# A change to a kernel

A Trainium2 kernel in raw Bass. Each change is traced through the code before it is run; then its result is given, and at the end why.

## The inputs

From the reference program:

~~~python
D_MODEL = 1024
BATCH = 1
SEQ = 512
DEPTH = 1
DEC_BATCH = 8
DEC_SEQ = 8
PAST_LEN = 4096
PAGE_SIZE = 128
RET_HEADS = 4
RET_DK = 128
RET_DV = 128
GLA_HEADS = 4
GLA_DK = 64
GLA_DV = 128
GLA_GATE_RANK = 16
GLA_GATE_NORM = 16.0
CHUNK = 64
ROPE_BASE = 10000.0
N_EXPERTS = 64
TOP_K = 8
N_GROUPS = 8
TOPK_GROUPS = 4
EXPERT_FF = 256
SHARED_FF = 256
ROUTED_SCALE = 2.5
MOE_BLOCK = 128
EPS = 1e-6
RET_QK_W = RET_HEADS * RET_DK
RET_V_W = RET_HEADS * RET_DV
GLA_QK_W = GLA_HEADS * GLA_DK
GLA_V_W = GLA_HEADS * GLA_DV
MIX_W = RET_V_W + GLA_V_W
IN_WIDTHS = (RET_QK_W, RET_QK_W, RET_V_W, RET_V_W,
             GLA_QK_W, GLA_QK_W, GLA_V_W, GLA_V_W, GLA_GATE_RANK)
IN_W = sum(IN_WIDTHS)
IN_SPLITS = tuple(int(s) for s in np.cumsum(IN_WIDTHS)[:-1])
kernel_name = "hybrid_retention_gla_moe_step"
_drawn_inputs = setup_inputs
def setup_inputs(seed: int = 0) -> dict:
    key = jax.random.key(seed)
    ks = jax.random.split(key, 32)
    f32 = jnp.float32
    def nrm(k, shape, scale):
        return jax.random.normal(k, shape, f32) * scale
    L = DEPTH
    D = D_MODEL
    return {
        "x_prompt": nrm(ks[0], (BATCH, SEQ, D), 1.0),
        "x_sample": nrm(ks[1], (DEC_BATCH, DEC_SEQ, D), 1.0),
        "state_ret": nrm(ks[2], (L, DEC_BATCH, RET_HEADS, RET_DK, RET_DV), 0.5),
        "state_gla": nrm(ks[3], (L, DEC_BATCH, GLA_HEADS, GLA_DK, GLA_DV), 1.0),
        "c_prompt": nrm(ks[4], (BATCH, D), 1.0),
        "c_sample": nrm(ks[5], (DEC_BATCH, D), 1.0),
        "w_ada": nrm(ks[6], (L, D, 6 * D), 0.2 * D ** -0.5),
        "b_ada": nrm(ks[7], (L, 6 * D), 0.02),
        "norm_pre_mix": 1.0 + nrm(ks[8], (L, D), 0.05),
        "norm_post_mix": 1.0 + nrm(ks[9], (L, D), 0.05),
        "norm_pre_ffn": 1.0 + nrm(ks[10], (L, D), 0.05),
        "norm_post_ffn": 1.0 + nrm(ks[11], (L, D), 0.05),
        "w_in": nrm(ks[12], (L, D, IN_W), D ** -0.5),
        "gla_gate_up": nrm(ks[13], (L, GLA_GATE_RANK, GLA_QK_W), GLA_GATE_RANK ** -0.5),
        "gla_gate_bias": nrm(ks[14], (L, GLA_QK_W), 0.1),
        "ret_norm_w": 1.0 + nrm(ks[15], (L, RET_HEADS, RET_DV), 0.05),
        "ret_norm_b": nrm(ks[16], (L, RET_HEADS, RET_DV), 0.02),
        "gla_norm_w": 1.0 + nrm(ks[17], (L, GLA_HEADS, GLA_DV), 0.05),
        "w_out": nrm(ks[18], (L, MIX_W, D), MIX_W ** -0.5),
        "w_router": nrm(ks[19], (L, D, N_EXPERTS), D ** -0.5),
        "router_bias": nrm(ks[20], (L, N_EXPERTS), 0.01),
        "w_exp_gate": nrm(ks[21], (L, N_EXPERTS, D, EXPERT_FF), D ** -0.5),
        "w_exp_up": nrm(ks[22], (L, N_EXPERTS, D, EXPERT_FF), D ** -0.5),
        "w_exp_down": nrm(ks[23], (L, N_EXPERTS, EXPERT_FF, D), EXPERT_FF ** -0.5),
        "w_sh_gate": nrm(ks[24], (L, D, SHARED_FF), D ** -0.5),
        "w_sh_up": nrm(ks[25], (L, D, SHARED_FF), D ** -0.5),
        "w_sh_down": nrm(ks[26], (L, SHARED_FF, D), SHARED_FF ** -0.5),
    }
def setup_inputs(seed=0):
    import zlib
    import numpy as np
    out = dict(_drawn_inputs(seed))
    spreads = {}
    factors = {'norm_post_mix': 6.328,
     'norm_pre_ffn': 2.808,
     'norm_post_ffn': 8.0,
     'ret_norm_w': 6.888,
     'ret_norm_b': 8.0,
     'gla_norm_w': 5.802}
    for name, (base, spread) in spreads.items():
        noise = np.random.default_rng([zlib.crc32(name.encode()), seed]).standard_normal(out[name].shape)
        drawn = base * np.exp(spread * noise) if base else spread * noise
        out[name] = jnp.asarray(drawn.astype(out[name].dtype))
    for name, factor in factors.items():
        out[name] = (out[name] * factor).astype(out[name].dtype)
    return out
~~~

## The kernel

This version passes the check below. Parts that the changes do not touch are left out, as marked.

~~~python
import concourse.bass as bass
from concourse import mybir
from concourse.alu_op_type import AluOpType as ALU
from contextlib import ExitStack
import numpy as np
F32 = mybir.dt.float32
F32R = mybir.dt.float32r
I32 = mybir.dt.int32
U32 = mybir.dt.uint32
ACT = mybir.ActivationFunctionType
AX = mybir.AxisListType
P = 128
D = 1024
KT = D // P
SEQ, SB, SS = 512, 8, 8
NS = SB * SS
N = SEQ + NS
PT = SEQ // P
NT = PT + 1
ROWS = [P] * PT + [NS]
H, DK, GK, DV, RANK = 4, 128, 64, 128, 16
HP = H // 2
CH = 64
NCH = SEQ // CH
RET_W, GK_W = H * DK, H * GK
C_RQ, C_RK, C_RV, C_RG = 0, RET_W, 2 * RET_W, 3 * RET_W
C_GQ = 4 * RET_W
C_GK = C_GQ + GK_W
C_GV = C_GK + GK_W
C_GG = C_GV + RET_W
C_GA = C_GG + RET_W
IN_W = C_GA + RANK
C_GO = C_GQ
E, G, TOPK, TOPG, FF = 64, 8, 8, 4, 256
FK = FF // P
EPS = 1e-6
SCALE = 2.5
PAST = 4096
NCOND = 1 + SB
GAMMA = [1.0 - 2.0 ** (-5.0 - h) for h in range(H)]
EMPTY = 8192.0
FAR = 1.0e6
T = 104
MAXC = -(-N // T)
MAX_BLOCKS = E + N * TOPK // T
MIN_BLOCKS = -(-N * TOPK // T)
ECOL = E + 1
U = 4
RING = 2
AHEAD = 4
GATHER_AHEAD = 3
_consts = {}
_width = 0
def _col(name, n):
    global _width
    _consts[name] = (_width, n)
    _width += n
for _n, _w in [("ident", P), ("ones", P), ("before", P), ("maskg", P), ("gmid", P), ("gcum", P), ("gend", P),
               ("gmid_s", NS), ("gcum_s", NS), ("gend_s", NS), ("maskg_s", NS), ("chunk", 2), ("chunk_s", SB),
               ("dret", H * SEQ), ("dret_s", H * NS), ("cos", NT * 64), ("sin", NT * 64), ("kpow", NT * H),
               ("qpow_s", H * NS), ("seq_cols", SB * NS), ("seq_rows", SB), ("selp", P), ("sels", NS),
               ("upto", E), ("count", P), ("tok", NT), ("tok8", NT)]:
    _col(_n, _w)
CONST_W = _width
MOD0 = CONST_W
PROJ0 = MOD0 + 6 * D
WORK0 = PROJ0 + NT * IN_W
HT0 = WORK0 + 10752
ST0 = HT0 + KT * N
ARENA_W = ST0 + 6 * D
RING_AT = [WORK0, ST0]
W_COLS = (2 * KT * FF, FK * D)
def _constants():
    a = np.zeros((P, CONST_W), np.float32)
    def put(name, v):
        v = np.asarray(v, np.float32)
        v = v.reshape(v.shape[0], -1)
        o, n = _consts[name]
        assert v.shape[1] == n, (name, v.shape, n)
        a[:v.shape[0], o:o + n] = v
# ... lines 81 to 84 left out
    def gates(size, chunk, suffix):
        j, t = np.arange(size)[:, None], np.arange(size)[None, :]
        same = j // chunk == t // chunk
        mid = t // chunk * chunk + chunk // 2 - 1
        cum = same & (j <= t)
        put("gcum" + suffix, cum / 16.0)
        put("gmid" + suffix, (cum.astype(float) - (same & (j <= mid))) / 16.0)
        put("gend" + suffix, (same & (j > t)) / 16.0)
        put("maskg" + suffix, cum)
        put("chunk" + suffix, (j // chunk == np.arange(size // chunk)[None, :]) / 16.0)
# ... lines 95 to 104 left out
    pos = np.concatenate([np.arange(SEQ), np.tile(PAST + np.arange(SS), SB), np.zeros(P - NS)]).astype(np.float32)
# ... lines 106 to 120 left out
    put("sels", (np.arange(NCOND)[:, None] == 1 + np.arange(NS)[None, :] // SS))
    put("upto", np.arange(E)[:, None] <= np.arange(E)[None, :])
    put("count", np.broadcast_to(i[None, :], (P, P)))
    tok = np.arange(NT)[None, :] * P + i[:, None]
    put("tok", tok - EMPTY)
    put("tok8", tok * TOPK - 1 - EMPTY)
    return a
def hybrid_step(nc, x_prompt, x_sample, state_ret, state_gla, c_prompt, c_sample, w_ada, b_ada, norm_pre_mix,
                norm_post_mix, norm_pre_ffn, norm_post_ffn, w_in, gla_gate_up, gla_gate_bias, ret_norm_w,
                ret_norm_b, gla_norm_w, w_out, w_router, router_bias, w_exp_gate, w_exp_up, w_exp_down, w_sh_gate,
                w_sh_up, w_sh_down, consts, y_prompt, y_sample, ret_p, gla_p, ret_s, gla_s, mod_rows, h2_rows, expert_rows):
    ctx = ExitStack()
    with ctx:
        def sb(name, shape, dt=F32):
            return ctx.enter_context(nc.sbuf_tensor(name, shape, dt))
        def sem(name):
            return ctx.enter_context(nc.semaphore(name))
        def over_arena(name, at, shape):
            with nc.sbuf_tensor(name + "_from", [P, at], F32), nc.sbuf_tensor(name, shape, F32R) as t:
                return t
        GW = 300
        NG = IN_W // GW
# ... lines 143 to 150 left out
        arena = ctx.enter_context(nc.sbuf_tensor("arena", [P, ARENA_W], F32))
        def region(at, *dims, rows=P, start=0):
            n = int(np.prod(dims))
            v = arena[start:start + rows, at:at + n]
            if len(dims) == 2:
                return v.rearrange("p (a b) -> p a b", a=dims[0])
            if len(dims) == 3:
                return v.rearrange("p (a b c) -> p a b c", a=dims[0], b=dims[1])
            if len(dims) == 4:
                return v.rearrange("p (a b c d) -> p a b c d", a=dims[0], b=dims[1], c=dims[2])
            return v
        def K(name, rows=P):
            o, n = _consts[name]
            return arena[0:rows, o:o + n]
# ... lines 165 to 177 left out
        ss = sb("ss", [P, 4, NT])
        rstd = sb("rstd", [P, 4, NT])
# ... lines 180 to 194 left out
        PR_OFF = [0, 512, 896, 1152]
# ... lines 196 to 216 left out
        shared = region(PROJ0 + 5 * D, NT, D)
        bcg2 = region(PROJ0 + 10 * D, 2, D)
# ... lines 219 to 228 left out
        def small(*dims, rows=P):
            at = small_at[0]
            small_at[0] += int(np.prod(dims))
            assert small_at[0] <= _consts["dret"][0] + H * SEQ
            return region(at, *dims, rows=rows)
# ... lines 234 to 250 left out
        y_rows = region(HT0, 2, D)
        sh_act = region(WORK0 + 6144, NT, FF)
        sh_silu = region(WORK0 + 6144 + NT * FF, 2, FF)
        sh_actT = region(WORK0 + 6144 + (NT + 2) * FF, NT, FK, P)
        info = sb("info", [P, 2, NT * 3])
        slot_info_kept = sb("slot_info_kept", [P, 3 * (MAX_BLOCKS + U)])
        token_idx = sb("token_idx", [P, U], I32)
        row_idx = sb("row_idx", [P, U], I32)
        slot_w = sb("slot_w", [P, U])
        y_buf = [region(WORK0, TOPK, D), region(HT0, TOPK, D)]
        out_buf = region(MOD0, 2, D)
        sq2 = region(MOD0 + 2 * D, D)
        ps = ctx.enter_context(nc.psum_tensor("ps", [P, 8, 512], F32))
        s_const = sem("consts_in")
        s_cond = sem("cond_in")
        s_rows = sem("rows_in")
        s_small = sem("small_in")
# ... lines 268 to 368 left out
        s_sye = sem("shared_ready")
# ... lines 370 to 389 left out
        s_ys = [sem(f"y_rows_out{b}") for b in range(U)]
        s_tick = sem("rows_scattered")
        s_free = sem("y_rows_free")
        s_wt = sem("slot_weight_and_row_ready")
        s_pulse = sem("gpsimd_pulse")
        s_sq = sem("head_squares_ready")
        s_rowtile = sem("row_tile_changed")
        s_hw = sem("head_weights_in")
        s_yb = [sem("y_again0"), sem("y_again1")]
        s_add = sem("combined")
        s_q3 = sem("ffn_square_sum")
        s_r3 = sem("ffn_rstd")
        s_fin = sem("out_ready")
        s_out = sem("outputs_stored")
        GS_BANK, GO_BANK = (5, 0), (7, 1)
        block = ctx.enter_context(nc.Block())
        def tok_rows(a_prompt, a_sample, t):
            return a_prompt[0, t * P:(t + 1) * P, :] if t < PT else a_sample.rearrange("b s d -> (b s) d")
        def last_turn(eng):
            return eng.value_load(tab[0:1, 3, 0:1], min_val=-(-MIN_BLOCKS // U) - 1, max_val=-(-MAX_BLOCKS // U) - 1)
        @block.sync
        def _(sp):
# ... lines 412 to 420 left out
            with sp.Fori(1, 6) as i:
                for b in range(2):
                    sp.wait_ge(s_mod, 2 * i + b - 1)
                    sp.dma_start(w_ada_buf[:, b], ada[:, :, bass.ds((2 * i + b) * 512, 512)]).then_inc(s_wada[b], 16)
            for t in range(2):
                sp.dma_start(x_buf[0:ROWS[t], t % 2], tok_rows(x_prompt, x_sample, t)).then_inc(s_x[t % 2], 16)
            sp.dma_start(gate_up[:, :], gla_gate_up[0]).then_inc(s_small, 16)
            sp.dma_start(gate_bias[:, :], gla_gate_bias[0:1, :].broadcast_to([P, GK_W])).then_inc(s_small, 16)
# ... lines 429 to 434 left out
            for n, at in enumerate((2, 3, 4, 5)):
                sp.dma_start(mod_rows[:, n * D:(n + 1) * D], mod[0:NCOND, at * D:(at + 1) * D]).then_inc(s_mst, 16)
            for t in range(2, NT):
                sp.wait_ge(s_h, t - 1)
                sp.dma_start(x_buf[0:ROWS[t], t % 2], tok_rows(x_prompt, x_sample, t)).then_inc(s_x[t % 2], 16)
            with sp.Fori(1, NG) as g:
                sp.wait_ge(s_wlo, g)
                sp.dma_start(w_in_buf, win[:, :, bass.ds(g * GW, GW)]).then_inc(s_win, 16)
            sp.wait_ge(s_pj, NG * NT)
            sp.dma_start(s0_ret, state_ret[0].rearrange("b h d v -> d b h v")).then_inc(s_st, 16)
# ... lines 445 to 451 left out
            sp.wait_ge(s_rste, 1)
            sp.dma_start(ret_p[0, 0].rearrange("h d v -> d h v"), ret_out).then_inc(s_out, 16)
            sp.wait_ge(s_rkve, 2 * H)
            sp.dma_start(ret_s[0].rearrange("b h d v -> d b h v"), s0_ret).then_inc(s_out, 16)
            sp.wait_ge(s_rso, H)
            sp.wait_ge(s_ro, H)
# ... lines 458 to 460 left out
            for h in range(H):
                sp.dma_start(gla_p[0, 0, h], s_gla[(h % 2) * GK:(h % 2 + 1) * GK, NCH, h // 2, :]).then_inc(s_out, 16)
            sp.wait_ge(s_gkve, 2 * H)
            for h in range(H):
                sp.dma_start(gla_s[0, :, h].rearrange("b d v -> d b v"),
                             s0_gla[(h % 2) * GK:(h % 2 + 1) * GK, :, h // 2, :]).then_inc(s_out, 16)
            sp.wait_ge(s_goe, NT)
            sp.wait_ge(s_out, 16 * (2 + 2 * H))
            sp.dma_start(w_out_buf, w_out[0].rearrange("(k p) n -> p k n", p=P)).then_inc(s_wout, 16)
            sp.dma_start(bc2[:, 0:3].rearrange("p c d -> p (c d)"), mod_rows[0:1, 0:3 * D].broadcast_to([P, 3 * D])).then_inc(s_bc2, 16)
# ... lines 471 to 473 left out
            for t in range(NT):
                if t >= 2:
                    sp.wait_ge(s_x1, t - 1)
                sp.dma_start(x_buf[0:ROWS[t], t % 2], tok_rows(x_prompt, x_sample, t)).then_inc(s_xr[t % 2], 16)
                if t == 2:
                    sp.dma_start(bcg2[:, 0], mod_rows[0:1, 3 * D:4 * D].broadcast_to([P, D])).then_inc(s_bcg, 16)
                    for b in range(SB):
                        sp.dma_start(bcg2[b * SS:(b + 1) * SS, 1],
                                     mod_rows[1 + b:2 + b, 3 * D:4 * D].broadcast_to([SS, D])).then_inc(s_bcg, 16)
            for t in range(NT):
                sp.wait_ge(s_h2, t + 1)
                sp.dma_start(h2_rows[t * P:t * P + ROWS[t], :], h2_buf[0:ROWS[t], t % 2]).then_inc(s_h2d[t % 2], 16)
            def load_block(j, b, wait):
                r = b % RING
                e = sp.value_load(tab[0:1, 2, bass.ds(j, 1)] if not isinstance(j, int) else tab[0:1, 2, j:j + 1],
                                  min_val=0, max_val=E - 1)
                if wait:
                    sp.wait_ge(s_gu, j - RING + 1)
                gate = w_exp_gate[0, bass.ds(e, 1)].rearrange("a (p k) f -> (a p) k f", k=KT)
                up = w_exp_up[0, bass.ds(e, 1)].rearrange("a (p k) f -> (a p) k f", k=KT)
                down = w_exp_down[0, bass.ds(e, 1)].rearrange("a (p k) d -> (a p) k d", k=FK)
                sp.dma_start(w_gu[r][:, 0], gate).then_inc(s_wgu[b], 16)
                sp.dma_start(w_gu[r][:, 1], up).then_inc(s_wgu[b], 16)
                if wait:
                    sp.wait_ge(s_dlo, j - RING + 1)
                sp.dma_start(w_dn[r], down).then_inc(s_wdn[b], 16)
            sp.wait_ge(s_tab, 1)
            sp.wait_ge(s_wo, NT)
            sp.wait_ge(s_h2, NT)
            for j in range(U):
                load_block(j, j, j >= RING)
            last = last_turn(sp)
            with sp.Fori(0, last) as i:
                for b in range(U):
                    load_block(i * U + (U + b), b, True)
            sp.wait_ge(s_y, last * U + U)
            sp.wait_ge(s_tick, 1)
            rows_by_tok = expert_rows.rearrange("(n k) d -> n k d", k=TOPK)
            for t in range(NT):
                if t >= 2:
                    sp.wait_ge(s_add, t - 1)
                sp.dma_start(y_buf[t % 2][0:ROWS[t]], rows_by_tok[t * P:t * P + ROWS[t]]).then_inc(s_yb[t % 2], 16)
                if t >= 1:
                    sp.wait_ge(s_fin, t)
                    sp.dma_start(tok_rows(y_prompt, y_sample, t - 1), out_buf[0:ROWS[t - 1], (t - 1) % 2]).then_inc(s_out, 16)
            sp.wait_ge(s_fin, NT)
            sp.dma_start(tok_rows(y_prompt, y_sample, NT - 1), out_buf[0:ROWS[NT - 1], (NT - 1) % 2]).then_inc(s_out, 16)
            sp.wait_ge(s_out, 16 * (2 + 2 * H + NT))
        @block.gpsimd
        def _(g):
            steps = [0]
            def step(ins):
                steps[0] += 1
                ins.then_inc(s_g, 1)
                g.wait_ge(s_g, steps[0])
            g.sem_inc(s_free, 2)
            step(g.memset(minus_half[:, :], -0.5))
            def inverse_root(out, total, cols, width, ready):
                step(g.tensor_scalar(out, total, 1.0 / width, EPS, ALU.mult, ALU.add))
                g.tensor_tensor(out, out, minus_half[0:out.shape[0], 0:cols], ALU.pow).then_inc(ready, 1)
            for t in range(NT):
                R = ROWS[t]
                g.wait_ge(s_ss, t + 1)
                inverse_root(rstd[0:R, 0, t:t + 1], ss[0:R, 0, t:t + 1], 1, D, s_rs)
            for t in range(NT):
                R = ROWS[t]
                g.wait_ge(s_nv, t + 1)
                inverse_root(head_rs[0:R, t], head_ss[0:R, t], 2 * H, DV, s_nr)
            for t in range(NT):
                R = ROWS[t]
                g.wait_ge(s_q1, t + 1)
                inverse_root(rstd[0:R, 1, t:t + 1], ss[0:R, 1, t:t + 1], 1, D, s_r1)
                g.wait_ge(s_q2, t + 1)
                inverse_root(rstd[0:R, 2, t:t + 1], ss[0:R, 2, t:t + 1], 1, D, s_r2)
            last_gather = g.to_reg(N - 1)
            last_scatter = g.to_reg(N * TOPK - 1)
            def gather(j, b, wait=True):
                g.wait_ge(s_idx, j + 1)
                if wait:
                    g.wait_ge(s_xt, j - 1)
                g.sem_inc(s_pulse, 1)
                g.indirect_dma_start(x_rows[0:T, b % 2], None, h2_rows[:, :],
                                     bass.IndirectOffsetOnAxis(token_idx[0:T, b:b + 1].bitcast(U32), 0),
                                     bounds_check=last_gather, oob_is_err=False).then_inc(s_xg[b % 2], 16)
            def scatter(j, b):
                g.wait_ge(s_ya, j + 2)
                g.wait_ge(s_yv, j + 2)
                g.sem_inc(s_pulse, 1)
                g.indirect_dma_start(expert_rows[:, :], bass.IndirectOffsetOnAxis(row_idx[0:T, b:b + 1].bitcast(U32), 0),
                                     y_rows[0:T, b % 2], None, bounds_check=last_scatter,
                                     oob_is_err=False).then_inc(s_ys[b], 16)
            g.wait_ge(s_sye, NT)
            step(g.memset(x_rows, 0.0))
            g.wait_ge(s_h2, NT)
            g.wait_ge(s_h2d[0], 48)
            g.wait_ge(s_h2d[1], 32)
            g.wait_ge(s_tab, 1)
            for j in range(GATHER_AHEAD):
                gather(j, j, j >= 2)
            def turn(i, is_last):
                for b in range(U):
                    if not is_last or b + GATHER_AHEAD < U:
                        gather(i * U + (b + GATHER_AHEAD), (b + GATHER_AHEAD) % U)
                    scatter(i * U + b, b)
                    g.wait_ge(s_ys[b], 16 * i + 16)
                    g.sem_inc(s_free, 1)
            last = last_turn(g)
            with g.Fori(0, last) as i:
                turn(i, False)
            turn(last, True)
            g.sem_inc(s_tick, 1)
            for t in range(NT):
                R = ROWS[t]
                g.wait_ge(s_q3, t + 1)
                inverse_root(rstd[0:R, 3, t:t + 1], ss[0:R, 3, t:t + 1], 1, D, s_r3)
        @block.scalar
        def _(a):
            steps = [0]
            def step(ins):
                steps[0] += 1
                ins.then_inc(s_a, 1)
                a.wait_ge(s_a, steps[0])
            def high_part(g, b):
                a.wait_ge(s_win, 16 * g + 16)
                if not (isinstance(g, int) and g < 2):
                    a.wait_ge(s_pj, g * NT - NT)
                a.activation(w_hi[b][:, :, :], w_in_buf, ACT.Copy).then_inc(s_whi, 1)
# ... lines 601 to 604 left out
            for n in range(4):
                a.wait_ge(s_bc, n + 1)
                R = P if n < 2 else NS
                a.activation(bc1[0:R, n].rearrange("p (c n) -> p c n", c=2), ps[0:R, 2 * n:2 * n + 2], ACT.Copy).then_inc(s_bc_ev, 1)
            for t in range(NT):
                R = ROWS[t]
                a.wait_ge(s_x[t % 2], 16 * (t // 2 + 1))
                if t:
                    a.wait_ge(s_ss, t)
                a.activation(square_junk[0:R], x_buf[0:R, t % 2], ACT.Square, accum_out=ss[0:R, 0, t:t + 1]).then_inc(s_ss, 1)
                if t == 0:
                    a.wait_ge(s_mst, 64)
# ... lines 617 to 623 left out
            def projected(g):
                for t in range(NT):
                    a.wait_ge(s_pj, g * NT + (t + 1))
                    a.activation(proj[0:ROWS[t], t, bass.ds(g * GW, GW)], ps[0:ROWS[t], t, 0:GW],
                                 ACT.Copy).then_inc(s_pj_ev, 1)
# ... lines 629 to 636 left out
            for t in range(NT):
                R = ROWS[t]
# ... lines 639 to 660 left out
            for t in range(NT):
                R = ROWS[t]
# ... lines 663 to 672 left out
            for t in range(NT):
                R = ROWS[t]
# ... lines 675 to 688 left out
            for t in range(NT):
                R = ROWS[t]
                step(a.activation(proj[0:R, t, C_RG:C_RG + RET_W], proj[0:R, t, C_RG:C_RG + RET_W], ACT.Silu))
                a.activation(proj[0:R, t, C_GG:C_GG + RET_W], proj[0:R, t, C_GG:C_GG + RET_W], ACT.Silu).then_inc(s_ng, 1)
            for t in range(NT):
                R = ROWS[t]
                a.wait_ge(s_nq, t + 1)
                step(a.activation(proj[0:R, t, C_RK:C_RK + RET_W], proj[0:R, t, C_RQ:C_RQ + RET_W], ACT.Square))
                a.activation(proj[0:R, t, C_RV:C_RV + RET_W], proj[0:R, t, C_GO:C_GO + RET_W], ACT.Square).then_inc(s_sq, 1)
            for t in range(NT):
                R = ROWS[t]
# ... lines 700 to 704 left out
            for t in range(NT):
                R = ROWS[t]
                a.wait_ge(s_wo, t + 1)
                a.activation(sq_junk2[0:R].rearrange("p (c n) -> p c n", c=2), ps[0:R, 2 * (t % 2):2 * (t % 2) + 2],
                             ACT.Square, accum_out=ss[0:R, 1, t:t + 1]).then_inc(s_q1, 1)
                a.wait_ge(s_q1, t + 1)
                a.wait_ge(s_x1, t + 1)
                a.activation(sq_junk2[0:R], x1[0:R, t], ACT.Square, accum_out=ss[0:R, 2, t:t + 1]).then_inc(s_q2, 1)
                a.wait_ge(s_q2, t + 1)
                for half in range(2):
# ... lines 715 to 718 left out
            for t in range(NT):
                R = ROWS[t]
                a.wait_ge(s_lg, t + 1)
                a.activation(scores[0:R, t], ps[0:R, 6 + t % 2, 0:E], ACT.Sigmoid).then_inc(s_sig, 1)
            for t in range(NT):
                R = ROWS[t]
# ... lines 725 to 728 left out
            for t in range(NT):
                R = ROWS[t]
# ... lines 731 to 733 left out
            for t in range(NT):
                R = ROWS[t]
                a.wait_ge(s_sy, t + 1)
                a.activation(shared[0:R, t].rearrange("p (c n) -> p c n", c=2), ps[0:R, 4 + 2 * (t % 2):6 + 2 * (t % 2)],
                             ACT.Copy).then_inc(s_sye, 1)
            def silu(j, b):
                a.wait_ge(s_gu, j + 1)
                a.activation(silu_g[0:T, b % 2], ps[0:T, b % 2, 0:FF], ACT.Silu).then_inc(s_si, 1)
            def x_low(j, b):
                a.wait_ge(s_xt, j + 1)
                a.activation(xT[:, b % 2, 0:4, :], ps[:, 4, 0:4 * T].rearrange("p (k r) -> p k r", k=4), ACT.Copy).then_inc(s_xta, 1)
            def down_high(j, b, turns):
                a.wait_ge(s_wdn[b % U], 16 * turns)
                if not (isinstance(j, int) and j < 1):
                    a.wait_ge(s_y, j)
                a.activation(down_hi[:, :, :], w_dn[b % RING], ACT.Copy).then_inc(s_dhi, 1)
            a.wait_ge(s_tab, 1)
            a.wait_ge(s_sye, NT)
            for j in range(2):
                x_low(j, j)
# ... lines 754 to 756 left out
            def turn(i, is_last):
                for b in range(U):
                    if not is_last or b + 1 < U:
                        silu(i * U + (b + 1), b + 1)
                    if not is_last or b + 2 < U:
                        x_low(i * U + (b + 2), b + 2)
                    a.wait_ge(s_y, i * U + (b + 1))
                    a.wait_ge(s_wt, i * (2 * U) + (2 * b + 2))
                    a.wait_ge(s_free, i * U + (b + 1))
                    a.activation(y_rows[0:T, b % 2, 0:512], ps[0:T, 2], ACT.Copy, scale=slot_w[0:T, b:b + 1]).then_inc(s_ya, 1)
                    if not is_last or b + 1 < U:
                        down_high(i * U + (b + 1), b + 1, i + ((b + 1) // U + 1))
            last = last_turn(a)
            with a.Fori(0, last) as i:
                turn(i, False)
            turn(last, True)
            for t in range(NT):
                R = ROWS[t]
                a.wait_ge(s_add, t + 1)
                a.activation(sq2[0:R], y_buf[t % 2][0:R, 0], ACT.Square, accum_out=ss[0:R, 3, t:t + 1]).then_inc(s_q3, 1)
                a.wait_ge(s_q3, t + 1)
        @block.vector
        def _(v):
            steps = [0]
            def step(ins):
                steps[0] += 1
                ins.then_inc(s_v, 1)
                v.wait_ge(s_v, steps[0])
            def mark(ins, s, k):
                ins.then_inc(s, 1)
                v.wait_ge(s, k)
            def hT_low_part(t):
                R = ROWS[t]
                for half in range(2):
                    v.wait_ge(s_hT, 2 * t + half + 1)
                    at = (slice(None), slice(4 * half, 4 * half + 4), slice(t * P, t * P + R))
                    v.tensor_tensor(hT_lo[at], ps[:, (2 * t + half) % 4].rearrange("p (k r) -> p k r", k=4)[:, :, 0:R],
                                    hT_hi[at].bitcast(F32), ALU.subtract).then_inc(s_hTl, 1)
            def low_part(g, b):
                v.wait_ge(s_whi, g + 1)
                v.tensor_tensor(w_lo[b][:, :, :], w_in_buf, w_hi[b][:, :, :].bitcast(F32), ALU.subtract).then_inc(s_wlo, 1)
# ... lines 798 to 802 left out
            with v.Fori(0, 6) as i:
                for b in range(2):
                    v.wait_ge(s_mod, 2 * i + b + 1)
                    v.tensor_tensor(mod[0:NCOND, bass.ds((2 * i + b) * 512, 512)], ps[0:NCOND, b],
                                    ada_bias[:, bass.ds((2 * i + b) * 512, 512)], ALU.add).then_inc(s_mod_ev, 1)
            v.wait_ge(s_mod_ev, 2 + 12)
            for at, n, one in ((1, 0, 1.0), (2, 1, 0.0), (4, 2, 1.0), (5, 3, 0.0)):
# ... lines 810 to 812 left out
            for t in range(NT):
                R = ROWS[t]
                if t == 0:
                    v.wait_ge(s_bc_ev, 4)
                A, S = (0, 1) if t < PT else (2, 3)
# ... lines 818 to 831 left out
            def rotate(t):
                R = ROWS[t]
                qk = proj[0:R, t, 0:2 * RET_W].rearrange("p (h c d) -> p h c d", h=2 * H, c=2)
                lo, hi = qk[:, :, 0], qk[:, :, 1]
                c = K("cos", R)[:, t * 64:(t + 1) * 64].unsqueeze(1).broadcast_to([R, 2 * H, 64])
                s = K("sin", R)[:, t * 64:(t + 1) * 64].unsqueeze(1).broadcast_to([R, 2 * H, 64])
                r4 = [rot[0:R, n].rearrange("p (h d) -> p h d", h=2 * H) for n in range(4)]
                for n, (x, f) in enumerate(((lo, c), (hi, s), (lo, s), (hi, c))):
                    step(v.tensor_tensor(r4[n], x, f, ALU.mult))
                step(v.tensor_tensor(lo, r4[0], r4[1], ALU.subtract))
                mark(v.tensor_tensor(hi, r4[2], r4[3], ALU.add), s_rot, t + 1)
# ... lines 843 to 853 left out
            for t in range(NT):
                R = ROWS[t]
# ... lines 856 to 901 left out
            for t in range(NT):
                R = ROWS[t]
# ... lines 904 to 911 left out
            for t in range(NT):
                R = ROWS[t]
# ... lines 914 to 921 left out
            for t in range(NT):
                R = ROWS[t]
# ... lines 924 to 968 left out
            for t in range(NT):
                R = ROWS[t]
                v.wait_ge(s_sq, t + 1)
                mark(v.tensor_reduce(head_ss[0:R, t], proj[0:R, t, C_RK:C_RK + 2 * RET_W].rearrange("p (h v) -> p h v", h=2 * H), AX.X, ALU.add), s_nv, t + 1)
            for t in range(NT):
                R = ROWS[t]
# ... lines 975 to 992 left out
            for t in range(NT):
                R = ROWS[t]
# ... lines 995 to 1011 left out
            for t in range(NT):
                R = ROWS[t]
# ... lines 1014 to 1036 left out
                step(v.tensor_scalar(inf[:, :, 0], tk, 0.0, K("tok", R)[:, t:t + 1], ALU.mult, ALU.add))
                step(v.tensor_tensor_scan(sel2[0:R], tk, zeros[0:R], 0.0, ALU.add, ALU.add))
                mark(v.tensor_scalar(inf[:, :, 1], sel2[0:R], K("tok8", R)[:, t:t + 1], None, ALU.add), s_tk, t + 1)
# ... lines 1040 to 1062 left out
            mark(v.tensor_scalar(in_reach[:, :], K("count", E), blocks_e[:, 2:3], None, ALU.is_ge), s_rch, 1)
# ... lines 1064 to 1066 left out
            step(v.tensor_tensor(c_row, K("count", 1), ps[0:1, 3, P:2 * P], ALU.subtract))
# ... lines 1068 to 1073 left out
            step(v.tensor_scalar(n_row, K("count", 1), float(U), rowf[:, 3, 0:1], ALU.mult, ALU.is_lt))
# ... lines 1075 to 1077 left out
            def slots(j, b):
                col = v.value_load(tab[0:1, 0, bass.ds(j, 1)] if not isinstance(j, int) else tab[0:1, 0, j:j + 1],
                                   min_val=0, max_val=(MAXC * ECOL - 1) * NT)
                e = v.value_load(tab[0:1, 1, bass.ds(j, 1)] if not isinstance(j, int) else tab[0:1, 1, j:j + 1],
                                 min_val=0, max_val=E * NT * 3)
                v.tensor_copy(info[:, b % 2], info_tab[:, bass.ds(e, NT * 3)]).then_inc(s_oh, 1)
                v.tensor_tensor(onehot[:, b % 2], K("count")[:, 0:T].unsqueeze(1).broadcast_to([P, NT, T]),
                                pos_tab[:, bass.ds(col, NT)].unsqueeze(2).broadcast_to([P, NT, T]),
                                ALU.is_equal).then_inc(s_oh, 1)
            def slot_info(j, b):
                v.wait_ge(s_info, j + 1)
                at = 3 * j if isinstance(j, int) else j * 3
                v.tensor_copy(slot_info_kept[0:T, bass.ds(at, 3)], ps[0:T, 7, 0:3]).then_inc(s_kept, 1)
                v.tensor_scalar(token_idx[0:T, b:b + 1], ps[0:T, 7, 0:1], EMPTY, None, ALU.add).then_inc(s_idx, 1)
            def row_and_weight(j, b):
                v.wait_ge(s_kept, j + 1)
                at = 3 * j if isinstance(j, int) else j * 3
                v.tensor_copy(slot_w[0:T, b:b + 1], slot_info_kept[0:T, bass.ds(at + 2, 1)]).then_inc(s_wt, 1)
                v.tensor_scalar(row_idx[0:T, b:b + 1], slot_info_kept[0:T, bass.ds(at + 1, 1)], EMPTY, None,
                                ALU.add).then_inc(s_wt, 1)
            def act(j, b):
                v.wait_ge(s_si, j + 1)
                v.tensor_tensor(act_rows[0:T, b % 2].rearrange("q (k p) -> q k p", k=FK),
                                silu_g[0:T, b % 2].rearrange("q (p k) -> q k p", k=FK),
                                ps[0:T, b % 2, FF:2 * FF].rearrange("q (p k) -> q k p", k=FK), ALU.mult).then_inc(s_act, 1)
            def act_T(j, b):
                v.wait_ge(s_at, j + 1)
                raw = ps[:, 6, 0:FK * T].rearrange("p (k r) -> p k r", k=FK)
                v.tensor_copy(actT_hi[:, b % 2], raw).then_inc(s_ate, 1)
                v.wait_ge(s_ate, j * 2 + 1)
                v.tensor_tensor(actT_lo[:, b % 2], raw, actT_hi[:, b % 2].bitcast(F32), ALU.subtract).then_inc(s_ate, 1)
            def down_low(j, b):
                v.wait_ge(s_dhi, j + 1)
                v.tensor_tensor(down_lo[:, :, :], w_dn[b % RING], down_hi[:, :, :].bitcast(F32), ALU.subtract).then_inc(s_dlo, 1)
            def x_high(j, b):
                v.wait_ge(s_xt, j + 1)
                v.tensor_copy(xT[:, b % 2, 4:8, :], ps[:, 5, 0:4 * T].rearrange("p (k r) -> p k r", k=4)).then_inc(s_xtv, 1)
            v.wait_ge(s_sye, NT)
            v.wait_ge(s_h2d[0], 48)
            v.wait_ge(s_h2d[1], 32)
# ... lines 1118 to 1126 left out
            def turn(i, is_last):
                for b in range(U):
                    if not is_last or b + 1 < U:
                        act(i * U + (b + 1), b + 1)
                    if not is_last or b + 2 < U:
                        x_high(i * U + (b + 2), b + 2)
                    if not is_last or b + AHEAD < U:
                        slots(i * U + (b + AHEAD), b + AHEAD)
                    v.wait_ge(s_y, i * U + (b + 1))
                    v.wait_ge(s_wt, i * (2 * U) + (2 * b + 2))
                    v.wait_ge(s_free, i * U + (b + 1))
                    v.tensor_scalar(y_rows[0:T, b % 2, 512:1024], ps[0:T, 3], slot_w[0:T, b:b + 1], None, ALU.mult).then_inc(s_yv, 1)
                    if not is_last or b + 1 < U:
                        act_T(i * U + (b + 1), b + 1)
                        row_and_weight(i * U + (b + 1), (b + 1) % U)
                        down_low(i * U + (b + 1), b + 1)
                    if not is_last or b + AHEAD < U:
                        slot_info(i * U + (b + AHEAD), (b + AHEAD) % U)
            last = last_turn(v)
            with v.Fori(0, last) as i:
                turn(i, False)
            turn(last, True)
            v.wait_ge(s_bcg, 16 * (1 + SB))
            for t in range(NT):
                R = ROWS[t]
                o = t // PT
                v.wait_ge(s_yb[t % 2], 16 * (t // 2 + 1))
                y = y_buf[t % 2][0:R]
                step(v.tensor_tensor(y[:, 0:4], y[:, 0:4], y[:, 4:8], ALU.add))
                step(v.tensor_tensor(y[:, 0:2], y[:, 0:2], y[:, 2:4], ALU.add))
                step(v.tensor_tensor(y[:, 0], y[:, 0], y[:, 1], ALU.add))
                mark(v.tensor_tensor(y[:, 0], y[:, 0], shared[0:R, t], ALU.add), s_add, t + 1)
                v.wait_ge(s_r3, t + 1)
                if t >= 2:
                    v.wait_ge(s_out, 16 * (2 + 2 * H + t - 1))
                ob = out_buf[0:R, t % 2]
                step(v.scalar_tensor_tensor(out=ob, in0=y[:, 0], scalar=rstd[0:R, 3, t:t + 1], in1=bcg2[0:R, o],
                                            op0=ALU.mult, op1=ALU.mult))
                mark(v.tensor_tensor(ob, ob, x1[0:R, t], ALU.add), s_fin, t + 1)
        @block.tensor
        def _(pe):
            pe.wait_ge(s_const, 16)
            pe.wait_ge(s_silu, 1)
# ... lines 1170 to 1181 left out
            def broadcast(col, sample, bank):
                sel_rows = K("sels", NCOND) if sample else K("selp", NCOND)
                R = NS if sample else P
                for half in range(2):
                    o = pe.matmul(ps[0:R, bank + half], sel_rows, mod[0:NCOND, col * D + half * 512:col * D + half * 512 + 512],
                                  start=True, stop=True)
                o.then_inc(s_bc, 1)
# ... lines 1189 to 1191 left out
            def transpose_rows(src, t, banks, done, free, ahead, base=0):
                R = ROWS[t]
                for half in range(2):
                    n = 2 * t + half
                    if n >= ahead:
                        pe.wait_ge(free, base + n - ahead + 1)
                    for k in range(4):
                        kk = 4 * half + k
                        o = pe.transpose(ps[:, banks + n % ahead, k * P:k * P + R], src(kk), ident[0:R, 0:R])
                    o.then_inc(done, 1)
# ... lines 1202 to 1223 left out
            for h in range(H):
                for J in range(PT):
# ... lines 1226 to 1228 left out
                    pe.matmul(ps[:, 4 + J % 2, 0:n], qkT[:, H + h, J * P:(J + 1) * P], qkT[:, h, J * P:SEQ],
                              start=True, stop=True).then_inc(s_sc, 1)
                if h:
                    pe.wait_ge(s_rp, h)
                pe.matmul(ps[0:NS, 1, 0:NS], qkT[:, H + h, SEQ:N], qkT[:, h, SEQ:N], start=True, stop=True).then_inc(s_rsc, 1)
                for J in range(PT):
                    o = pe.matmul(ps[:, 0, h * DV:(h + 1) * DV], proj[:, J, C_RK + h * DK:C_RK + (h + 1) * DK],
# ... lines 1236 to 1263 left out
            for n in range(NT + 1):
                if n < NT:
                    if n >= 2:
                        pe.wait_ge(s_gate, n - 1)
                    R = ROWS[n]
# ... lines 1269 to 1277 left out
            for t in range(NT):
                R = ROWS[t]
# ... lines 1280 to 1291 left out
            for t in range(NT):
                R = ROWS[t]
# ... lines 1294 to 1354 left out
            def mixed_transposed(t):
                pe.wait_ge(s_nd, t + 1)
                transpose_rows(lambda k: proj[0:ROWS[t], t, (C_RQ + k * P) if k < 4 else (C_GO + (k - 4) * P):
                                              (C_RQ + k * P + P) if k < 4 else (C_GO + (k - 4) * P + P)],
                               t, 4, s_mt, s_mte, 2)
            def out_mm(t):
                pe.wait_ge(s_mte, 2 * t + 2)
                if t >= 2:
                    pe.wait_ge(s_x1, t - 1)
                for half in range(2):
                    for k in range(KT):
                        o = pe.matmul(ps[0:ROWS[t], 2 * (t % 2) + half], hT[:, k, t * P:t * P + ROWS[t]],
                                      w_out_buf[:, k, half * 512:half * 512 + 512], start=(k == 0), stop=(k == KT - 1))
                o.then_inc(s_wo, 1)
            def h2_transposed(t):
                pe.wait_ge(s_h2, t + 1)
                transpose_rows(lambda k: h2_buf[0:ROWS[t], t % 2, k * P:(k + 1) * P], t, 6, s_h2t, s_h2T, 2)
# ... lines 1372 to 1408 left out
            for t in range(NT):
                R = ROWS[t]
# ... lines 1411 to 1416 left out
            def shared_down(t):
                R = ROWS[t]
                if t >= 2:
                    pe.wait_ge(s_sye, t - 1)
                for half in range(2):
                    for k in range(FK):
                        o = pe.matmul(ps[0:R, 4 + 2 * (t % 2) + half], sh_actT[:, t, k, 0:R],
                                      w_sh_down_buf[:, k, half * 512:half * 512 + 512], start=(k == 0), stop=(k == FK - 1))
                o.then_inc(s_sy, 1)
# ... lines 1426 to 1436 left out
            def slot_info(j, b):
                pe.wait_ge(s_oh, j * 2 + 2)
                if not (isinstance(j, int) and j < 1):
                    pe.wait_ge(s_idx, j)
                    pe.wait_ge(s_kept, j)
                for t in range(NT):
                    o = pe.matmul(ps[0:T, 7, 0:3], onehot[:, b % 2, t], info[:, b % 2, t * 3:(t + 1) * 3],
                                  start=(t == 0), stop=(t == NT - 1))
                o.then_inc(s_info, 1)
            def x_transposed(i, b):
                pe.wait_ge(s_xg[b % 2], 16 * (i * (U // 2) + (b // 2 + 1)))
                for k in range(KT):
                    o = pe.transpose(ps[:, 4 + k // 4, (k % 4) * T:(k % 4 + 1) * T], x_rows[0:T, b % 2, k * P:(k + 1) * P],
                                     ident[0:T, 0:T])
                o.then_inc(s_xt, 1)
            def gate_up_mm(j, b, turns):
                pe.wait_ge(s_wgu[b % U], 32 * turns)
                pe.wait_ge(s_xta, j + 1)
                pe.wait_ge(s_xtv, j + 1)
                for k in range(KT):
                    o = pe.matmul(ps[0:T, b % 2], xT[:, b % 2, k], w_gu[b % RING][:, :, k, :], start=(k == 0), stop=(k == KT - 1))
                o.then_inc(s_gu, 1)
            def act_transposed(j, b):
                pe.wait_ge(s_act, j + 1)
                for k in range(FK):
                    o = pe.transpose(ps[:, 6, k * T:(k + 1) * T], act_rows[0:T, b % 2, k * P:(k + 1) * P], ident[0:T, 0:T])
                o.then_inc(s_at, 1)
            def down_mm(j, b):
                pe.wait_ge(s_dlo, j + 1)
                pe.wait_ge(s_ate, j * 2 + 2)
                pe.wait_ge(s_ya, j + 1)
                pe.wait_ge(s_yv, j + 1)
                for half in range(2):
                    for k in range(FK):
                        for n, (x, w) in enumerate(((actT_hi, down_hi), (actT_hi, down_lo), (actT_lo, down_hi))):
                            o = pe.matmul(ps[0:T, 2 + half], x[:, b % 2, k], w[:, k, half * 512:half * 512 + 512],
                                          start=(k == 0 and n == 0), stop=(k == FK - 1 and n == 2))
                o.then_inc(s_y, 1)
# ... lines 1475 to 1481 left out
            def turn(i, is_last):
                for b in range(U):
                    if not is_last or b + 1 < U:
                        gate_up_mm(i * U + (b + 1), b + 1, i + ((b + 1) // U + 1))
                    if not is_last or b + 2 < U:
                        x_transposed(i, b + 2)
                    down_mm(i * U + b, b)
                    if not is_last or b + 1 < U:
                        act_transposed(i * U + (b + 1), b + 1)
                    if not is_last or b + AHEAD < U:
                        slot_info(i * U + (b + AHEAD), b + AHEAD)
# ... lines 1493 to 1496 left out
def kernel(**inputs):
# ... lines 1498 to 1508 left out
    for name in names + ["consts"]:
        a = arrays["in_" + name]
        args.append(nc.dram_tensor("in_" + name, a.shape, mybir.dt.from_np(a.dtype), kind="ExternalInput").ap())
    outs = [("y_prompt", (1, SEQ, D)), ("y_sample", (SB, SS, D)), ("ret_prompt", (1, 1, H, DK, DV)),
            ("gla_prompt", (1, 1, H, GK, DV)), ("ret_sample", (1, SB, H, DK, DV)), ("gla_sample", (1, SB, H, GK, DV))]
    for name, shape in outs:
        args.append(nc.dram_tensor("out_" + name, shape, F32, kind="ExternalOutput").ap())
    args.append(nc.dram_tensor("mod_rows", (NCOND, 4 * D), F32, kind="Internal").ap())
    args.append(nc.dram_tensor("h2_rows", (N, D), F32, kind="Internal").ap())
    args.append(nc.dram_tensor("expert_rows", (N * TOPK, D), F32, kind="Internal").ap())
# ... lines 1519 to 1522 left out
~~~

## The check

Each version is built for the chip and then run in the instruction-level simulator with its race detector on. The run must end, and the outputs must be finite and agree with the reference within bounds. A version can fail by a data race, a semaphore race, a deadlock, NaN or inf, wrong values, a read of memory that it has not written, or a refusal by the build. The simulator fills memory that was never written with NaN and refuses most reads of bytes that still belong to an earlier tile. The race detector takes semaphore waits and drains, with what follows from them, as order. Queue order serves between TensorE's matmuls and transposes, except in the row-tile case below; on another engine it does not order a compute instruction's write after an earlier compute instruction's read, whatever the distance. It also counts as data races, when nothing orders them, two engines on one PSUM bank and 32-partition quadrant, reads included; two matmuls from different row tiles of one tiling mode into one bank and quadrant; and two Pool instructions in which different Q7 cores both read or both write the same 16 partitions, the cores being counted from each operand's start partition. A wait on an engine's compute instruction covers its earlier compute instructions. Most reads of SBUF or PSUM bytes last written under another tensor's name are refused, padding included.

## Change 1, to the kernel above

~~~diff
--- before.py
+++ after.py
@@ -59,7 +59,7 @@
                ("gmid_s", NS), ("gcum_s", NS), ("gend_s", NS), ("maskg_s", NS), ("chunk", 2), ("chunk_s", SB),
                ("dret", H * SEQ), ("dret_s", H * NS), ("cos", NT * 64), ("sin", NT * 64), ("kpow", NT * H),
                ("qpow_s", H * NS), ("seq_cols", SB * NS), ("seq_rows", SB), ("selp", P), ("sels", NS),
-               ("upto", E), ("count", P), ("tok", NT), ("tok8", NT)]:
+               ("upto", E), ("count", P), ("tok", NT), ("tok8", NT), ("pad_row", 1)]:
     _col(_n, _w)
 CONST_W = _width
 MOD0 = CONST_W
@@ -124,6 +124,7 @@
     tok = np.arange(NT)[None, :] * P + i[:, None]
     put("tok", tok - EMPTY)
     put("tok8", tok * TOPK - 1 - EMPTY)
+    put("pad_row", N + i[:, None])
     return a
 def hybrid_step(nc, x_prompt, x_sample, state_ret, state_gla, c_prompt, c_sample, w_ada, b_ada, norm_pre_mix,
                 norm_post_mix, norm_pre_ffn, norm_post_ffn, w_in, gla_gate_up, gla_gate_bias, ret_norm_w,
@@ -257,8 +258,8 @@
         token_idx = sb("token_idx", [P, U], I32)
         row_idx = sb("row_idx", [P, U], I32)
         slot_w = sb("slot_w", [P, U])
-        y_buf = [region(WORK0, TOPK, D), region(HT0, TOPK, D)]
-        out_buf = region(MOD0, 2, D)
+        ffn_rows = region(WORK0, NT, D)
+        out_buf = region(WORK0 + NT * D, NT, D)
         sq2 = region(MOD0 + 2 * D, D)
         ps = ctx.enter_context(nc.psum_tensor("ps", [P, 8, 512], F32))
         s_const = sem("consts_in")
@@ -395,8 +396,8 @@
         s_sq = sem("head_squares_ready")
         s_rowtile = sem("row_tile_changed")
         s_hw = sem("head_weights_in")
-        s_yb = [sem("y_again0"), sem("y_again1")]
-        s_add = sem("combined")
+        s_init = sem("shared_rows_stored")
+        s_yb = [sem("ffn_rows_low_in"), sem("ffn_rows_high_in")]
         s_q3 = sem("ffn_square_sum")
         s_r3 = sem("ffn_rstd")
         s_fin = sem("out_ready")
@@ -500,24 +501,26 @@
             sp.wait_ge(s_tab, 1)
             sp.wait_ge(s_wo, NT)
             sp.wait_ge(s_h2, NT)
-            for j in range(U):
-                load_block(j, j, j >= RING)
+            for j in range(RING):
+                load_block(j, j, False)
+            for t in range(NT):
+                sp.wait_ge(s_sye, t + 1)
+                sp.dma_start(expert_rows[t * P:t * P + ROWS[t], :], shared[0:ROWS[t], t]).then_inc(s_init, 16)
+            for j in range(RING, U):
+                load_block(j, j, True)
             last = last_turn(sp)
             with sp.Fori(0, last) as i:
                 for b in range(U):
                     load_block(i * U + (U + b), b, True)
             sp.wait_ge(s_y, last * U + U)
             sp.wait_ge(s_tick, 1)
-            rows_by_tok = expert_rows.rearrange("(n k) d -> n k d", k=TOPK)
-            for t in range(NT):
-                if t >= 2:
-                    sp.wait_ge(s_add, t - 1)
-                sp.dma_start(y_buf[t % 2][0:ROWS[t]], rows_by_tok[t * P:t * P + ROWS[t]]).then_inc(s_yb[t % 2], 16)
-                if t >= 1:
-                    sp.wait_ge(s_fin, t)
-                    sp.dma_start(tok_rows(y_prompt, y_sample, t - 1), out_buf[0:ROWS[t - 1], (t - 1) % 2]).then_inc(s_out, 16)
+            for t in range(NT):
+                sp.dma_start(ffn_rows[0:ROWS[t], t], expert_rows[t * P:t * P + ROWS[t], :]).then_inc(s_yb[t // 3], 16)
+            for t in range(NT - 1):
+                sp.wait_ge(s_fin, t + 1)
+                sp.dma_start(tok_rows(y_prompt, y_sample, t), out_buf[0:ROWS[t], t]).then_inc(s_out, 16)
             sp.wait_ge(s_fin, NT)
-            sp.dma_start(tok_rows(y_prompt, y_sample, NT - 1), out_buf[0:ROWS[NT - 1], (NT - 1) % 2]).then_inc(s_out, 16)
+            sp.dma_start(tok_rows(y_prompt, y_sample, NT - 1), out_buf[0:ROWS[NT - 1], NT - 1]).then_inc(s_out, 16)
             sp.wait_ge(s_out, 16 * (2 + 2 * H + NT))
         @block.gpsimd
         def _(g):
@@ -546,7 +549,6 @@
                 g.wait_ge(s_q2, t + 1)
                 inverse_root(rstd[0:R, 2, t:t + 1], ss[0:R, 2, t:t + 1], 1, D, s_r2)
             last_gather = g.to_reg(N - 1)
-            last_scatter = g.to_reg(N * TOPK - 1)
             def gather(j, b, wait=True):
                 g.wait_ge(s_idx, j + 1)
                 if wait:
@@ -560,8 +562,7 @@
                 g.wait_ge(s_yv, j + 2)
                 g.sem_inc(s_pulse, 1)
                 g.indirect_dma_start(expert_rows[:, :], bass.IndirectOffsetOnAxis(row_idx[0:T, b:b + 1].bitcast(U32), 0),
-                                     y_rows[0:T, b % 2], None, bounds_check=last_scatter,
-                                     oob_is_err=False).then_inc(s_ys[b], 16)
+                                     y_rows[0:T, b % 2], None, compute_op=ALU.add).then_inc(s_ys[b], 16)
             g.wait_ge(s_sye, NT)
             step(g.memset(x_rows, 0.0))
             g.wait_ge(s_h2, NT)
@@ -577,6 +578,7 @@
                     scatter(i * U + b, b)
                     g.wait_ge(s_ys[b], 16 * i + 16)
                     g.sem_inc(s_free, 1)
+            g.wait_ge(s_init, 16 * NT)
             last = last_turn(g)
             with g.Fori(0, last) as i:
                 turn(i, False)
@@ -772,8 +774,8 @@
             turn(last, True)
             for t in range(NT):
                 R = ROWS[t]
-                a.wait_ge(s_add, t + 1)
-                a.activation(sq2[0:R], y_buf[t % 2][0:R, 0], ACT.Square, accum_out=ss[0:R, 3, t:t + 1]).then_inc(s_q3, 1)
+                a.wait_ge(s_yb[t // 3], 48 if t < 3 else 32)
+                a.activation(sq2[0:R], ffn_rows[0:R, t], ACT.Square, accum_out=ss[0:R, 3, t:t + 1]).then_inc(s_q3, 1)
                 a.wait_ge(s_q3, t + 1)
         @block.vector
         def _(v):
@@ -1093,8 +1095,8 @@
                 v.wait_ge(s_kept, j + 1)
                 at = 3 * j if isinstance(j, int) else j * 3
                 v.tensor_copy(slot_w[0:T, b:b + 1], slot_info_kept[0:T, bass.ds(at + 2, 1)]).then_inc(s_wt, 1)
-                v.tensor_scalar(row_idx[0:T, b:b + 1], slot_info_kept[0:T, bass.ds(at + 1, 1)], EMPTY, None,
-                                ALU.add).then_inc(s_wt, 1)
+                v.tensor_scalar(row_idx[0:T, b:b + 1], slot_info_kept[0:T, bass.ds(at, 1)], EMPTY, K("pad_row", T),
+                                ALU.add, ALU.min).then_inc(s_wt, 1)
             def act(j, b):
                 v.wait_ge(s_si, j + 1)
                 v.tensor_tensor(act_rows[0:T, b % 2].rearrange("q (k p) -> q k p", k=FK),
@@ -1150,17 +1152,9 @@
             for t in range(NT):
                 R = ROWS[t]
                 o = t // PT
-                v.wait_ge(s_yb[t % 2], 16 * (t // 2 + 1))
-                y = y_buf[t % 2][0:R]
-                step(v.tensor_tensor(y[:, 0:4], y[:, 0:4], y[:, 4:8], ALU.add))
-                step(v.tensor_tensor(y[:, 0:2], y[:, 0:2], y[:, 2:4], ALU.add))
-                step(v.tensor_tensor(y[:, 0], y[:, 0], y[:, 1], ALU.add))
-                mark(v.tensor_tensor(y[:, 0], y[:, 0], shared[0:R, t], ALU.add), s_add, t + 1)
                 v.wait_ge(s_r3, t + 1)
-                if t >= 2:
-                    v.wait_ge(s_out, 16 * (2 + 2 * H + t - 1))
-                ob = out_buf[0:R, t % 2]
-                step(v.scalar_tensor_tensor(out=ob, in0=y[:, 0], scalar=rstd[0:R, 3, t:t + 1], in1=bcg2[0:R, o],
+                ob = out_buf[0:R, t]
+                step(v.scalar_tensor_tensor(out=ob, in0=ffn_rows[0:R, t], scalar=rstd[0:R, 3, t:t + 1], in1=bcg2[0:R, o],
                                             op0=ALU.mult, op1=ALU.mult))
                 mark(v.tensor_tensor(ob, ob, x1[0:R, t], ALU.add), s_fin, t + 1)
         @block.tensor
~~~

### Trace

1. The hunks, in the diff's order.
   - Constants: a one-column entry "pad_row" is added, holding `N + i`. `CONST_W`, and every arena offset after it, moves by one word.
   - Buffers: `y_buf` is replaced by `ffn_rows` at `WORK0`, and `out_buf` moves from `MOD0` to `WORK0 + NT * D` with NT slots.
   - Semaphores: `s_add` goes, `s_init` comes, and the two `s_yb` are renamed and count by `t // 3`.
   - sync: two block loads, then five stores of `shared` into `expert_rows`, then the other loads. The tail reads 576 rows.
   - gpsimd: `scatter` loses its bounds check and gains `compute_op=ALU.add`. A wait on `s_init` is added.
   - scalar: the square reads `ffn_rows` behind `s_yb`.
   - vector: `row_idx` comes from the token column with a `min`, and the tail loses its four sums.

2. Layout. The old `CONST_W` sums to 5296 and the new one to 5297. `MOD0` follows it, so "pad_row" is not inside `mod`. The `small` regions are bounded by `_consts["dret"][0] + H * SEQ`, far below the new column. Neighbours such as "count" are still read in `slots`, and no printed line writes the new column. The arena grows by 4 bytes. The offsets passed to `over_arena` move by the same word. Their call sites are left out, and any rounding by the allocator is not shown, so no finding rests there.

3. Index values. A real slot holds `tok - EMPTY`; adding 8192 gives 0..575, and `min` with 576+i leaves it unchanged. An empty slot has no one-hot match, sums to 0, becomes 8192, and is cut to 576+i. For T = 104 the pad rows are 576..679, within the 4608 rows, so dropping the bounds check causes no access outside. One block belongs to one expert, so its tokens are distinct, and the pad rows differ by partition. The Trainium skill's DMA page demands unique indices in one accumulating scatter; they are unique. The operand `K("pad_row", T)` is a float32 [104, 1] pointer scalar starting at partition 0, as is the input. That is legal on VectorE.

4. Do accumulates overlap between blocks? After each `scatter`, `g.wait_ge(s_ys[b], 16 * i + 16)` waits for that DMA. Turn 0 waits for 16 on each of four semaphores, turn 1 for 32, and the last turn for 16*last+16. The same page warns that an accumulate reads its destination and writes it later; the full completion wait closes that between blocks.

5. Is the seed in place first? SP waits `s_sye` at t+1 before each store, and five stores give `s_init` = 80. `g.wait_ge(s_init, 16 * NT)` precedes every `turn`, hence every `scatter`. The seeded rows are `t * P:t * P + ROWS[t]`: 0..127, 128..255, 256..383, 384..511 and 512..575. That order is complete for token rows.

6. Can the new SP wait deadlock? `s_sye` comes from `shared_down` and the scalar copies, and no printed wait on that path needs an expert block. SP loads blocks 0 and 1 first. Blocks 2 and 3 wait for `s_gu` 1 and 2, and the weights for those two matmuls are already issued. No cycle appears.

7. Tail buffers. `ffn_rows` covers WORK0..+5120 and `out_buf` +5120..+10240, under the 10752 words of that region. Ring slot 0 occupies the first 6144 words. The load follows `sp.wait_ge(s_y, last * U + U)`; that count is downstream of `s_dlo`, itself downstream of `s_dhi`, so PE, ScalarE and VectorE have read the weights. The store to `out_buf` also follows `s_r3`, and through `s_q3` and `s_yb` the same SP waits. Shared-expert scratch below +9216 was consumed before `s_sye`. What else may lie at +9216..+10240 is left out, but this chain orders it.

8. Tail counts. `s_yb[0]` gets three DMAs and is awaited at 48; `s_yb[1]` gets two and is awaited at 32. These are full totals, so no partial count is trusted. The vector reads `ffn_rows` after `s_r3`, which follows the scalar's wait. Each output slot is used once, so losing the `s_out` wait exposes no reuse. `s_out` still ends at 16*(2+8+5).

9. Arithmetic. The seeded row is the shared result, and each scatter adds the weighted expert row. The removed tree formed the same sum. `s_tick` follows the last scatter completion, so SP reads final rows. Only rows 0..575 are read back.

10. Who writes rows 576..679 before the first accumulate reads them? `expert_rows` is an Internal DRAM tensor. The five stores stop at row 575. The old scatter wrote it plainly and never read it through the destination; the new one, per the DMA page, reads its destination. No printed line writes a pad row first.

11. Are pad rows reached on every run? At most 4608 assignments spread over 64 experts in blocks of 104, and an expert's last block is partly empty unless its count divides by 104. The average is 72, so even early blocks have empty slots. The first such scatter adds a zero row (`slot_w` is 0 and `x_rows` was cleared) to bytes that the simulator holds as NaN. The sum stays NaN in the pad row, and the next visit reads that.

12. Could it stay harmless? The NaN never enters `ffn_rows`, so outputs would be finite and right if the simulator ignores an accumulate's read of its destination. The check, however, counts reads of memory the version has not written.

13. Weighing. Ordering, counts, uniqueness and layout close on printed lines. The unwritten pad rows are reached on every schedule and are the first fault met, at an early scatter. The forecast is a refusal for reading memory never written. A report as NaN on the way is the close alternative, and a pass remains possible if the destination read goes unchecked.

Verdict before the run: it reads memory that it has not written, or goes out of bounds (chance of passing: 42 in 100).

### Result

The version passed the check. It also gave the right result on a Trainium2 chip.

## Why change 1 passed

A near version failed with a semaphore race:

~~~text
SemaphoreRace: DVE (I-3138) waits for semaphore $254 outputs_stored >= 176, which can be met by SP (I-401) (incremented it to 176) and also by SP (I-403) (incremented it to 192): on hardware the wait may pass after either.
~~~

From that version to this one:

~~~diff
--- before.py
+++ after.py
@@ -260,5 +260,5 @@
         slot_w = sb("slot_w", [P, U])
         ffn_rows = region(WORK0, NT, D)
-        out_buf = region(MOD0, 2, D)
+        out_buf = region(WORK0 + NT * D, NT, D)
         sq2 = region(MOD0 + 2 * D, D)
         ps = ctx.enter_context(nc.psum_tensor("ps", [P, 8, 512], F32))
@@ -519,7 +519,7 @@
             for t in range(NT - 1):
                 sp.wait_ge(s_fin, t + 1)
-                sp.dma_start(tok_rows(y_prompt, y_sample, t), out_buf[0:ROWS[t], t % 2]).then_inc(s_out, 16)
+                sp.dma_start(tok_rows(y_prompt, y_sample, t), out_buf[0:ROWS[t], t]).then_inc(s_out, 16)
             sp.wait_ge(s_fin, NT)
-            sp.dma_start(tok_rows(y_prompt, y_sample, NT - 1), out_buf[0:ROWS[NT - 1], (NT - 1) % 2]).then_inc(s_out, 16)
+            sp.dma_start(tok_rows(y_prompt, y_sample, NT - 1), out_buf[0:ROWS[NT - 1], NT - 1]).then_inc(s_out, 16)
             sp.wait_ge(s_out, 16 * (2 + 2 * H + NT))
         @block.gpsimd
@@ -1154,7 +1154,5 @@
                 o = t // PT
                 v.wait_ge(s_r3, t + 1)
-                if t >= 2:
-                    v.wait_ge(s_out, 16 * (2 + 2 * H + t - 1))
-                ob = out_buf[0:R, t % 2]
+                ob = out_buf[0:R, t]
                 step(v.scalar_tensor_tensor(out=ob, in0=ffn_rows[0:R, t], scalar=rstd[0:R, 3, t:t + 1], in1=bcg2[0:R, o],
                                             op0=ALU.mult, op1=ALU.mult))
~~~

The easy place to break is reuse of the output buffer in the tail. The near version kept two slots and `v.wait_ge(s_out, 16 * (2 + 2 * H + t - 1))`. At t = 2 that is 16 * 11 = 176. SP starts from 160, so store 0 makes 176 and store 1 makes 192. Store 1 waits only for `s_fin` 2, which the vector raises before its t = 2 wait, so both stores can be in flight. The message names exactly these two SP increments. The DMA page gives the chip-side reason: two DMAs in flight on one semaphore can fill a count before the first has landed, so slot 0 could be overwritten while still being read.

This version gives every tile its own slot, `ob = out_buf[0:R, t]`, and drops the wait. The remaining SP wait, for 16 * 15 = 240, is the full total.

The old kernel had the same wait. There the load of tile t was issued between stores t-2 and t-1, and the vector waited for it through `s_yb[t % 2]`. Likely the detector took that as covering store t-2; no message shows it. The DMA page says completion is not FIFO per issuing engine; on a chip the load's writes come after the store's reads only within one ring, and nothing is ordered across engines.

Token rows stay ordered by `g.wait_ge(s_init, 16 * NT)` and by a full `s_ys[b]` wait after each scatter.

The trace in hindsight. Step 13 went wrong. Steps 10 and 11 follow from the printed lines and the check's NaN fill, and the run does not contradict them. Step 10's "No printed line writes a pad row first" is true, but step 13 turned it into a refusal by assuming that the checker treats an accumulating DMA's destination as a read of never-written memory. Nothing printed says so, and the run did not refuse it.

The printed code showed the rows to be harmless to the result. `put("pad_row", N + i[:, None])` sends empty slots to 576 and up, while the only loads take `expert_rows[t * P:t * P + ROWS[t], :]`, which ends at row 575. Step 12 reached this, but made finite outputs depend on the simulator ignoring the destination read. They stay finite either way, since no pad row is loaded. Whether those rows hold NaN is not shown.

Step 8 was right that one slot per tile removes the reuse, but gave it one sentence and did not see that the removed wait was the dangerous line: with two slots, 176 has two possible sources.

To carry over. When tail stores share one semaphore, check whether an intermediate count can be met by a later store already in flight. When padding slots accumulate into spare rows, check whether any later load covers those rows before calling their contents a fault.
